# A change to a kernel

A Trainium2 kernel in raw Bass. Each change is traced through the code before it is run; then its result is given, and at the end why.

## The inputs

From the reference program:

~~~python
D_MODEL = 1024
BATCH = 1
SEQ = 256
DEPTH = 4
N_MIXERS = 3
N_RET_LAYERS = (DEPTH + 2) // 3
N_CONV_LAYERS = (DEPTH + 1) // 3
N_ATTN_LAYERS = DEPTH // 3
RET_QK_DIM = 256
RET_HEADS = D_MODEL // RET_QK_DIM
RET_V_DIM = 2 * RET_QK_DIM
RET_CHUNK = 128
RET_ROPE_BASE = 10000.0
RET_QK_WIDTH = RET_HEADS * RET_QK_DIM
RET_V_WIDTH = RET_HEADS * RET_V_DIM
RET_IN_WIDTH = 2 * RET_QK_WIDTH + 2 * RET_V_WIDTH
CONV_WIDTH = 31
CONV_PAD = (CONV_WIDTH - 1) // 2
ATTN_HEAD_DIM = 64
ATTN_HEADS = D_MODEL // ATTN_HEAD_DIM
DILATION_GROUPS = ((128, 1), (512, 4), (2048, 16))
N_ATTN_GROUPS = len(DILATION_GROUPS)
ATTN_IN_WIDTH = N_ATTN_GROUPS * 3 * ATTN_HEADS * ATTN_HEAD_DIM
ROPE_THETA = 500000.0
ROT_DIM = ATTN_HEAD_DIM // 4
FFN_HIDDEN = -(-8 * D_MODEL // (3 * 256)) * 256
RMS_EPS = 1e-6
LN_EPS = 1e-5
MASK_VALUE = -1e30
DEPTH_2 = 2
N_META = 16
EPS = 1e-6
A_HEADS = 4
A_WIDTH = D_MODEL
A_HEAD_DIM = A_WIDTH // A_HEADS
A_CHUNK = 64
B_WIDTH = D_MODEL
B_BLOCKS = 8
def setup_inputs(seed=0):
    out = dict(first_inputs(seed))
    for name, value in second_inputs(seed + 1).items():
        if name != "x":
            out[name + "_2"] = value
    return out
def setup_inputs(seed=0):
    import zlib
    import numpy as np
    out = dict(_drawn_inputs(seed))
    spreads = {}
    factors = {'mlstm_norm_2': 4.501,
     'lru_conv_b_2': 8.0,
     'lru_b_r_2': 200.0,
     'lru_b_i_2': 64.0,
     'c_lambda_2': 8.0,
     'c_subln_2': 20.739,
     'norm_mlp_2': 2.836,
     'lru_w_r_2': 3.277}
    for name, (base, spread) in spreads.items():
        noise = np.random.default_rng([zlib.crc32(name.encode()), seed]).standard_normal(out[name].shape)
        drawn = base * np.exp(spread * noise) if base else spread * noise
        out[name] = __import__('jax').numpy.asarray(drawn.astype(out[name].dtype))
    for name, factor in factors.items():
        out[name] = (out[name] * factor).astype(out[name].dtype)
    return out
~~~

## The kernel

This version passes the check below. Parts that the changes do not touch are left out, as marked.

~~~python
from contextlib import ExitStack
import math
import concourse.bass as bass
from concourse import mybir
import numpy as np
F32 = mybir.dt.float32
F32R = mybir.dt.float32r
ALU = mybir.AluOpType
ACT = mybir.ActivationFunctionType
AX = mybir.AxisListType.X
P = 128
D = 1024
DC = D // P
S1 = 256
META = 16
# ... lines 16 to 18 left out
RET_HEADS, RET_QK, RET_V = 4, 256, 512
# ... lines 20 to 37 left out
SLOTS = 4
SUB = 4
SUBS = 4
SLOT_TILES = 11
class Phase:
    def __init__(self, name, units, tiles=8, upo=1, pairs=False, body=0):
        self.name, self.units, self.tiles, self.upo, self.pairs = name, units, tiles, upo, pairs
        self.outs = units // upo
        self.body = body or max(SLOTS, 2 * upo)
        self.slots = next(n for n in (4, 3) if self.body % n == 0)
        self.sps = -(-tiles // SUB)
        self.subs = next(n for n in (4, 6) if self.body * self.sps % n == 0)
def plan():
    seq = []
    for layer in range(DEPTH):
# ... lines 53 to 64 left out
    loads, split = [0] * SLOTS, [0] * SLOTS
    for ph, after in zip(seq, seq[1:] + [None]):
        ph.out0, ph.pair0, ph.sub0, ph.after = out, pair, sub, after
        ph.chunkwise = ph.name.startswith("ffn_in")
        if after:
            after.before = ph
        ph.loads0, ph.split0 = list(loads), list(split)
# ... lines 72 to 82 left out
    first, second = {}, {}
# ... lines 84 to 87 left out
    half = 8
# ... lines 89 to 135 left out
        return np.ascontiguousarray(np.concatenate(list(parts.values()), 1), dtype=np.float32), where
# ... lines 137 to 150 left out
def build(nc, dram, out, const_at):
    at_a, at_b, at_c = const_at
    phases = plan()
    ph = {x.name: x for x in phases}
    with ExitStack() as ctx:
# ... lines 156 to 162 left out
        w_hi = [sbr(f"weights_hi{s}", [P, SUB, P]) for s in range(SUBS)]
        w_lo = [sbr(f"weights_lo{s}", [P, SUB, P]) for s in range(SUBS)]
# ... lines 165 to 178 left out
        rstd = sb("rstd", [P, S2])
# ... lines 180 to 187 left out
        PS = ctx.enter_context(nc.psum_tensor("acc", [P, 8, 512], F32))
# ... lines 189 to 193 left out
        proj1 = chunks(arena, 0, 48, S1)
        proj1_r = chunks(arena_r, 0, 48, S1)
# ... lines 196 to 203 left out
        part = chunks(arena, 24576, 2, S2)
# ... lines 205 to 214 left out
        ident, mean, ones, swap = const("ident"), const("mean"), const("ones"), const("swap")
# ... lines 216 to 224 left out
        split_ready = sem("split_ready")
        sub_multiplied = sem("sub_multiplied")
# ... lines 227 to 231 left out
        scaled = sem("post_scaled")
        out_evacuated = sem("out_evacuated")
# ... lines 234 to 237 left out
        squares_ready = sem("squares_ready")
        sum_ready = sem("sum_ready")
        rstd_ready = sem("rstd_ready")
# ... lines 241 to 249 left out
        FREE_BANKS, FREE_PAIRS, FREE_SUBS = 4, 2, 4
        def multiplied(phase, units):
            return units * phase.sps + (FREE_SUBS + phase.sub0)
        def evacuated(phase, n=None):
            return FREE_BANKS + phase.out0 + (phase.outs if n is None else n)
# ... lines 255 to 262 left out
        def spread(row, n):
            return row.unsqueeze(1).to_broadcast((row.shape[0], n, row.shape[1]))
# ... lines 265 to 267 left out
        ret_decay = region(arena, 64 * S1, RET_HEADS, 512)
        ret_p = region(arena, 72 * S1, 2, 512)
        ret_exp = region(arena, 72 * S1, 4, 512)
        ret_sq = region(arena, 76 * S1, 4, S1)
        ret_o = region(arena, 80 * S1, 4, S1)
        ret_hi = [proj1_r[:, 32 + n, :] for n in range(16)]
        ret_lo = [proj1_r[:, (2 * (n // 4) + n % 2) + (8 if n % 4 >= 2 else 0), :] for n in range(16)]
# ... lines 275 to 330 left out
        lam_s = chunks(arena, 64 * S2, 1, 2 * C_QK + 8)[:, 0, :]
        neg_lam = small[:, 30:31]
        subln = small[:, 31:32]
# ... lines 334 to 340 stand in the diff
        ab_sem = sems("ab_", "gate_sums log_in log_ready rows_ready floor_in floor_ready turned cols_ready v_turned "
                             "v_ready run_ready shifted w_ready scores_ready p_ready num_ready den_abs h_ready "
                             "squares_ready sum_ready rstd_ready mixed")
# ... lines 344 to 346 left out
        att_rounded, c_scaled, c_rounded = sem("att_rounded"), sem("c_output_scaled"), sem("c_output_rounded")
        c_sem = sems("c_", "lam_in lam_exp rotated roped v_staged v_turned v_ready scores_ready max_ready p_ready "
                           "pd_ready p_turned pt_ready o_ready squares_ready sum_ready rstd_ready mixed")
# ... lines 350 to 355 stand in the diff
        @block.sync
        def _(sp):
# ... lines 358 to 361 left out
            def load(phase, slot, unit):
                n = phase.tiles * P
                sp.dma_start(raw[slot][:, 0:phase.tiles, :].rearrange("p k f -> p (k f)"),
                             dram[phase.name][unit, :, 0:n]).then_inc(weights_loaded[slot], 16)
            for phase in phases:
                for s in range(phase.slots):
                    if phase.split0[s]:
                        sp.wait_ge(split_ready, phase.split0[s])
                    load(phase, s, s)
                with sp.Fori(1, phase.units // phase.slots) as i:
                    for s in range(phase.slots):
                        sp.wait_ge(split_ready, i * (phase.slots * phase.sps) + (phase.sub0 + (s - phase.slots + 1) * phase.sps))
# ... lines 374 to 397 left out
        def _(pe):
            def product(acc, hi, lo, src, first, last):
                src_hi, src_lo = src
                nc.tensor.matmul(acc, hi, src_hi, start=first, stop=False)
                nc.tensor.matmul(acc, hi, src_lo, start=False, stop=False)
                return nc.tensor.matmul(acc, lo, src_hi, start=False, stop=last)
            def multiply(phase, i, u, acc, src, ready=None):
                for k in range(phase.tiles):
                    kk = (u % phase.upo) * phase.tiles + k
                    sub = u * phase.sps + k // SUB
                    if k % SUB == 0:
                        pe.wait_ge(split_ready, i * (phase.body * phase.sps) + (phase.sub0 + sub + 1))
                    if ready:
                        pe.wait_ge(*ready(kk))
                    last = product(acc, w_hi[sub % phase.subs][:, k % SUB, :], w_lo[sub % phase.subs][:, k % SUB, :], src(kk),
# ... lines 413 to 422 stand in the diff
                            if u % 2 == 0:
                                pe.wait_ge(free, i * (body // 2) + (first_free + u // 2))
# ... lines 425 to 433 stand in the diff
                    pe.wait_ge(squares_ready, first + c + 1)
                    nc.tensor.matmul(PS[:, 4, 0:n], mean, sq[:, c % 4, 0:n], start=(c == 0), stop=(c == DC - 1))\
                        .then_inc(square_summed, 1)
            def post_sum(k, n, phase=None):
                chunks_added = DC if phase is None else DC - 1
# ... lines 439 to 443 left out
                last.then_inc(sum_ready, 1)
            def gated_pairs(phase, layer, src, ready):
                first = DC * (2 * layer + 1)
                for c in range(DC):
                    pe.wait_ge(split_ready, phase.sub0 + c + 1)
# ... lines 449 to 452 left out
                    last.then_inc(sub_multiplied, 1)
                def turn(i, again):
                    for u in range(phase.body):
# ... lines 456 to 460 left out
                        if not again and u == 0:
                            pe.wait_ge(square_summed, FREE_SQUARES + first + DC)
                            nc.tensor.matmul(PS[:, 3, 0:S1], mean, square_sum, start=True, stop=True).then_inc(mean_ready, 1)
# ... lines 464 to 502 stand in the diff
                    for u in range(phase.body):
                        g = u // 4
                        if u % 4 == 0:
                            pe.wait_ge(out_evacuated, i * (2 * groups) + (FREE_BANKS + phase.out0 + 2 * g - 2))
                        for s in range(phase.sps):
                            k = (u % 4) * phase.sps + s
                            sub = u * phase.sps + s
                            pe.wait_ge(split_ready, i * (phase.body * phase.sps) + (phase.sub0 + sub + 1))
# ... lines 511 to 513 left out
                            for t in range(2):
                                acc = PS[:, 2 * g + t, :]
# ... lines 516 to 519 left out
                            last.then_inc(sub_multiplied, 1)
            def conv(src, ready):
                C = conv_sem
# ... lines 523 to 553 left out
            def attention(src, ready):
# ... lines 555 to 570 left out
                def scores(i, it):
                    if it == 0:
                        pe.wait_ge(A["roped"], i * 3)
                    tile = slice(it * P, (it + 1) * P)
                    for g, (keys, at) in enumerate(((slice(0, S1), 0), (tile, S1), (tile, S1 + P))):
                        for e in range(2):
                            rows = slice(64 * e, 64 * e + 64)
                            last = nc.tensor.matmul(PS[:, 2 + 2 * it + e, at:at + keys.stop - keys.start],
                                                    att_q[rows, g, tile], att_k[rows, g, keys], start=True, stop=True)
                    last.then_inc(A["scores_ready"], 1)
# ... lines 581 to 774 left out
                                nc.tensor.matmul(PS[:, 5, 0:S2], mean, c_sq, start=True, stop=True).then_inc(A["sum_ready"], 1)
# ... lines 776 to 799 left out
            pe.sem_inc(sub_multiplied, FREE_SUBS)
# ... lines 801 to 804 left out
            def hidden(hi, lo, name):
                return (lambda k: (hi[:, k, :], lo[:, k, :])), (lambda k: (part_lo, hidden0[name] + k + 1))
            for layer in range(DEPTH):
                norm_sum(4 * layer, S1)
                src, ready = normed(2 * layer, S1)
                if layer % 3 == 0:
# ... lines 811 to 820 stand in the diff
                                  lambda k: (conv_sem["split"], k + 1))
                else:
                    attention(src, ready)
                    dense_outputs(ph["att_out"], lambda k: (att_hi[:, k, :], att_lo[:, k, :]), S1,
# ... lines 825 to 853 left out
        def _(act):
            chain = [0]
            def step(ins):
                chain[0] += 1
                ins.then_inc(act_chain, 1)
                act.wait_ge(act_chain, chain[0])
            def split_part(phase, i, u, j):
                slot = u % phase.slots
                n = min(SUB, phase.tiles - j * SUB)
                sub = u * phase.sps + j
                if j == 0:
                    act.wait_ge(weights_loaded[slot], i * (16 * phase.body // phase.slots)
                                + 16 * (phase.loads0[slot] + u // phase.slots + 1))
                act.wait_ge(sub_multiplied, i * (phase.body * phase.sps) + (phase.sub0 + sub + 1))
                nc.scalar.activation(w_hi[sub % phase.subs][:, 0:n, :], raw[slot][:, j * SUB:j * SUB + n, :], ACT.Copy)\
                    .then_inc(hi_ready, 1)
# ... lines 870 to 878 stand in the diff
                for u in range(phase.body):
                    if u + 1 < phase.body:
                        split(phase, turns - 1, u + 1)
                    elif phase.after:
# ... lines 883 to 886 left out
            def wait_unit(phase, i, u):
                act.wait_ge(sub_multiplied, i * (phase.body * phase.sps) + multiplied(phase, u + 1))
            def evacuate(phase, dst, n, func=ACT.Copy):
                def unit(i, u):
                    wait_unit(phase, i, u)
                    nc.scalar.activation(dst[:, i * phase.body + u, 0:n], PS[:, u % SLOTS, 0:n], func).then_inc(out_evacuated, 1)
                stream(phase, unit)
            def evacuate_values(j, phase):
                groups = phase.body // 4
                def unit(i, u):
                    g = u // 4
                    if j == 0 and u % 4 == 1:
                        act.wait_ge(ret_sem["exponent_ready"], 4)
                        nc.scalar.activation(ret_decay[:, i * groups + g, :], ret_exp[:, i * groups + g, :], ACT.Exp)\
                            .then_inc(ret_sem["decay_ready"], 1)
# ... lines 902 to 904 left out
                    act.wait_ge(ret_sem["roped"], 8 * j + 8)
                    for t in range(2):
# ... lines 907 to 927 stand in the diff
                    for u in range(phase.body):
                        if u + 1 < phase.body or not last:
                            split(phase, i, u + 1)
                        elif phase.after:
# ... lines 932 to 941 left out
            def square_h(k, phase, scaled_by=None, number=0):
                per = phase.body // phase.upo
                def unit(i, u):
                    if u % phase.upo < phase.upo - 1:
                        return
                    o = u // phase.upo
                    act.wait_ge(out_evacuated, i * per + evacuated(phase, o + 1))
                    act.wait_ge(y_added, i * per + (FREE_SQUARES - per + DC * post_index(k) + o + 1))
                    nc.scalar.activation(sq[:, o, :], h[:, i * per + o, :], ACT.Square).then_inc(y_squared, 1)
                    if scaled_by:
                        weight, col = scaled_by
                        nc.scalar.activation(xn_hi[S2][:, :, :][:, bass.ds(i * per + o, 1), :].rearrange("p c t -> p (c t)"),
                                             h[:, i * per + o, :], ACT.Copy,
                                             scale=param(weight, col, DC)[:, bass.ds(i * per + o, 1)]).then_inc(xh_ready, 1)
# ... lines 956 to 987 left out
            def gated_pairs(phase, layer):
# ... lines 989 to 991 left out
                def rounded(i, q, slot):
                    act.wait_ge(pair_done, i * 2 + (FREE_PAIRS + phase.pair0 + q + 1))
                    nc.scalar.activation(hid_hi[:, i * 2 + q, :], ffn_part[:, slot, :], ACT.Copy).then_inc(part_hi, 1)
# ... lines 995 to 1006 left out
                turns = phase.units // phase.body
# ... lines 1008 to 1024 left out
                turn(turns - 1, phase.after)
                rounded(turns - 1, 1, 1)
            def decay():
# ... lines 1028 to 1046 stand in the diff
                    q = u // 2
                    if u % 2 == 0:
                        wait_unit(phase, i, u)
                        nc.scalar.activation(silu[:, q, 0:S1], PS[:, u, 0:S1], ACT.Sigmoid,
                                             bias=param("conv_b_in", DC, DC)[:, bass.ds(i * 2 + q, 1)]).then_inc(gate_ready, 1)
# ... lines 1052 to 1058 left out
            def conv():
                C = conv_sem
                act.wait_ge(C["centered"], 1)
                nc.scalar.activation(conv_sq[:, :, :], conv_acc[:, :, :], ACT.Square).then_inc(C["squares_ready"], 1)
# ... lines 1063 to 1066 left out
                for c in range(DC):
                    nc.scalar.activation(conv_mix[:, c, :], conv_sq[:, c, :], ACT.Silu, bias=param("conv_ln_b", c),
                                         scale=param("conv_ln_g", c)).then_inc(C["mixed"], 1)
            def attention():
# ... lines 1071 to 1073 left out
                def exp(i, u):
                    act.wait_ge(A["max_ready"], i * 4 + (u - 3))
                    nc.scalar.activation(att_p[:, u % 2, :], att_s[:, u % 2, :], ACT.Exp, bias=att_max[:, u % 2, 1:2],
                                         scale=0.125, accum_out=att_den[:, u % 2:u % 2 + 1]).then_inc(A["p_ready"], 1)
                def scale_o(i, u):
# ... lines 1079 to 1081 left out
                    nc.scalar.activation(att_o[:, it, e * 64:(e + 1) * 64], PS[:, 7, S1 + u * 64:S1 + (u + 1) * 64], ACT.Copy,
                                         scale=att_rden[:, u % 2:u % 2 + 1]).then_inc(A["o_scaled"], 1)
# ... lines 1084 to 1187 left out
                def unit(i, u):
                    wait_unit(phase, i, u)
                    act.wait_ge(part_ready, i * phase.body + (hidden0[phase.name] - DEPTH * FFN + u + 1))
                    nc.scalar.activation(silu[:, u % 2, :], PS[:, u % SLOTS, 0:S2], ACT.Relu).then_inc(out_evacuated, 1)
# ... lines 1192 to 1254 left out
            for layer in range(DEPTH):
                if layer == 0:
                    step(nc.scalar.activation(lg, param("decay", 0, 16), ACT.Exp))
                    nc.scalar.activation(lg, lg, ACT.Ln, bias=one, scale=-1.0).then_inc(ret_sem["lg_ready"], 1)
# ... lines 1259 to 1262 left out
                if layer % 3 == 0:
                    j = layer // 3
                    evacuate(ph[f"ret_qk{layer}"], proj1, S1)
                    evacuate_values(j, ph[f"ret_v{layer}"])
# ... lines 1267 to 1274 stand in the diff
                    exp_tables()
                    conv()
                    exp_tables()
                    evacuate_y(4 * layer + 1, ph["conv_out"], bias="conv_b_out")
# ... lines 1279 to 1313 left out
        def _(dve):
            chain = [0]
            def step(ins):
                chain[0] += 1
                ins.then_inc(dve_chain, 1)
                dve.wait_ge(dve_chain, chain[0])
            stt = nc.vector.scalar_tensor_tensor
            def split_part(phase, i, u, j):
                slot = u % phase.slots
                n = min(SUB, phase.tiles - j * SUB)
                sub = u * phase.sps + j
                dve.wait_ge(hi_ready, i * (phase.body * phase.sps) + (phase.sub0 + sub + 1))
                nc.vector.tensor_tensor(w_lo[sub % phase.subs][:, 0:n, :], raw[slot][:, j * SUB:j * SUB + n, :],
                                        w_hi[sub % phase.subs][:, 0:n, :].bitcast(F32), ALU.subtract).then_inc(split_ready, 1)
# ... lines 1328 to 1336 stand in the diff
                            unit(i, u)
                for u in range(phase.body):
                    if u + 1 < phase.body:
                        split(phase, turns - 1, u + 1)
# ... lines 1341 to 1346 left out
            def wait_unit(phase, i, u):
                dve.wait_ge(sub_multiplied, i * (phase.body * phase.sps) + multiplied(phase, u + 1))
            def pre_norm(k, number, src, n, weight, col, residues=False):
                dve.wait_ge(rstd_ready, k + 1)
                def rest(c):
                    dve.wait_ge(xh_ready, DC * number + c + 1)
                    nc.vector.tensor_tensor(xn_lo[n][:, c, :], xt[:, c % 4, 0:n], xn_hi[n][:, c, :].bitcast(F32), ALU.subtract)\
                        .then_inc(x_split, 1)
                for c in range(DC):
                    if c >= 4:
                        dve.wait_ge(x_split, DC * number + c - 3)
                    out, value, scale = xt[:, c % 4, 0:n], src[:, c, 0:n], rstd[:, 0:n]
                    if residues:
                        out, value, scale = in_residues(out), by_residue(value), by_residue(scale)
# ... lines 1361 to 1365 left out
            def stream_late(phase, unit):
                turns = phase.units // phase.body
                def turn(i, first, last=False):
                    for u in range(phase.body):
# ... lines 1370 to 1375 left out
                        elif not first:
                            unit(i - 1, phase.body - 1)
                turn(0, True)
                with dve.Fori(1, turns - 1) as i:
# ... lines 1380 to 1386 stand in the diff
                if k >= 16 or k % 4 == 1:
                    step(nc.vector.memset(ssum[:, 0:n], 0.0))
                def output(i, u):
                    if u % phase.upo < phase.upo - 1:
# ... lines 1391 to 1394 left out
                    if unit:
                        unit(i, u)
                    dve.wait_ge(y_squared, i * per + (DC * post_index(k) + o + 1))
                    dve.wait_ge(y_added, i * per + (FREE_SQUARES + DC * post_index(k) + o))
# ... lines 1399 to 1405 stand in the diff
                def scale(c):
                    stt(y[:, c, 0:S1], y[:, c, 0:S1], param("norm_w", col + c), rstd[:, 0:S1], ALU.mult, ALU.mult).then_inc(scaled, 1)
                def rest(c):
                    dve.wait_ge(xh_ready, DC * number + c + 1)
                    stt(xn_lo[S1][:, c, :], x[:, c, :], param("norm_w", col + DC + c), xn_hi[S1][:, c, :].bitcast(F32),
                        ALU.mult, ALU.subtract).then_inc(x_split, 1)
                def add(c):
                    dve.wait_ge(scaled, posts + c + 1)
                    nc.vector.tensor_tensor(x[:, c, :], x[:, c, :], y[:, c, 0:S1], ALU.add).then_inc(x_ready, 1)
                split_part(phase, 0, 1, 1)
                dve.wait_ge(rstd_ready, k + 1)
# ... lines 1417 to 1438 left out
            def add_to_h(k, phase, scaled_by=None, number=0, factor=False):
                banks = SLOTS if phase.upo == 1 else 2
                per = phase.body // phase.upo
                def unit(i, u):
# ... lines 1443 to 1454 left out
                def rest(i, u):
                    o = u // phase.upo
                    m = i * per + o
                    weight, col = scaled_by
                    dve.wait_ge(xh_ready, i * per + (DC * number + o + 1))
                    stt(xn_lo[S2][:, bass.ds(m, 1), :].rearrange("p c t -> p (c t)"), h[:, m, :],
                        param(weight, col, DC)[:, bass.ds(m, 1)],
                        xn_hi[S2][:, bass.ds(m, 1), :].rearrange("p c t -> p (c t)").bitcast(F32), ALU.mult, ALU.subtract)\
                        .then_inc(x_split, 1)
# ... lines 1464 to 1468 left out
            def gated_pairs(phase, layer):
# ... lines 1470 to 1474 left out
                def rest(i, q, slot):
                    m = i * 2 + q
                    dve.wait_ge(part_hi, i * 2 + (FFN * layer + q + 1))
                    nc.vector.tensor_tensor(hid_lo[:, m, :], ffn_part[:, slot, :], hid_hi[:, m, :].bitcast(F32), ALU.subtract)\
                        .then_inc(part_lo, 1)
# ... lines 1480 to 1526 left out
            def square_relu(phase):
                first = hidden0[phase.name]
                def unit(i, u):
                    dve.wait_ge(out_evacuated, i * phase.body + evacuated(phase, u + 1))
                    nc.vector.tensor_tensor(part[:, u % 2, :], silu[:, u % 2, :], silu[:, u % 2, :], ALU.mult).then_inc(part_ready, 1)
                    dve.wait_ge(part_ready, i * phase.body + (first - DEPTH * FFN + u + 3))
                    m = i * phase.body + u
                    split_hidden(mlp_hi[:, m, :], mlp_lo[:, m, :], part[:, u % 2, :], i * phase.body, u, first)
                stream(phase, unit)
            def exponents(j):
                after, before = const("after"), const("before")
# ... lines 1538 to 1546 left out
            def rotate(j, phase):
                R = ret_sem
# ... lines 1549 to 1553 left out
                def begin(m, parity):
# ... lines 1555 to 1559 left out
                def end(m, parity):
                    x1, x2, t = parts(m, parity)
                    nc.vector.tensor_tensor(t[:, 2, :], x2, cos, ALU.mult).then_inc(R["half_rotated"], 1)
                    dve.wait_ge(R["half_rotated"], m * 2 + (16 * j + 2))
                    nc.vector.tensor_tensor(x1, t[:, 0, :], t[:, 1, :], ALU.subtract)
                    nc.vector.tensor_tensor(x2, t[:, 2, :], t[:, 3, :], ALU.add).then_inc(R["roped"], 1)
# ... lines 1566 to 1574 left out
                turns = phase.units // phase.body
                turn(0, True)
                with dve.Fori(1, turns - 1) as i:
                    turn(i, False)
# ... lines 1579 to 1612 stand in the diff
                mine = range(PE_TAPS, CONV_TAPS)
                half = len(mine) // 2
                def product(i, q):
                    u = 2 * q + 1
                    wait_unit(phase, i, u)
                    dve.wait_ge(gate_ready, i * 2 + (phase.pair0 + q + 1))
                    stt(conv_u[:, i * 2 + q, CONV_PAD:CONV_PAD + S1], PS[:, u, 0:S1],
                        param("conv_b_in", 0, DC)[:, bass.ds(i * 2 + q, 1)], silu[:, q, 0:S1], ALU.add, ALU.mult).then_inc(pair_done, 1)
                def taps(m, parity, numbers):
                    dve.wait_ge(pair_done, m + (FREE_PAIRS + phase.pair0 + 1))
                    for n in numbers:
                        w = param("conv_w_dw", 0, DC * CONV_TAPS)[:, bass.ds(m * CONV_TAPS + mine[n], 1)]
                        u = conv_u[:, m, mine[n]:mine[n] + S1]
                        acc = conv_odd[:, parity, :] if n % 2 else conv_acc[:, m, :]
# ... lines 1627 to 1654 left out
                turns = phase.units // phase.body
# ... lines 1656 to 1670 left out
                nc.vector.tensor_tensor(conv_sq, conv_acc, spread(rstd[:, 0:S1], DC), ALU.mult).then_inc(C["scaled"], 1)
# ... lines 1672 to 1794 left out
                def gated(hd):
                    for c in range(2):
                        last = nc.vector.tensor_tensor(ab_hh[:, c, :], ab_den[:, 1, :], PS[:, 3 + c, 0:S2], ALU.mult)
                    step(last)
                    nc.vector.tensor_tensor(ab_hh, ab_hh, proj2[:, 24 + 2 * hd:26 + 2 * hd, :], ALU.mult).then_inc(A["h_ready"], 1)
# ... lines 1800 to 1930 left out
                    nc.vector.tensor_tensor(c_k, c_k, c_t[:, 1, :], ALU.add).then_inc(A["roped"], 1)
# ... lines 1932 to 1999 left out
            def final_norm():
                dve.wait_ge(rstd_ready, 21)
                for c in range(DC):
                    stt(y[:, c, :], h[:, c, :], param("norm_final", c), rstd[:, :], ALU.mult, ALU.mult).then_inc(final_ready, 1)
# ... lines 2004 to 2009 left out
            stt(lam_t[:, 0, :], lam, -1.0, lam, ALU.mult, ALU.min).then_inc(lru_sem["lam_ready"], 1)
            for layer in range(DEPTH):
                j = layer // 3
                if layer == 0:
                    exponents(0)
                    split(phases[0], 0, 0)
                pre_norm(4 * layer, 2 * layer, x, S1, "norm_w", (4 * layer) * DC, layer % 3 == 2)
# ... lines 2017 to 2025 stand in the diff
                else:
                    attention()
                    sum_squares(4 * layer + 1, ph["att_out"], S1)
# ... lines 2029 to 2047 left out
def kernel(**inputs):
# ... lines 2049 to 2053 left out
    def units(w, halves=1):
        k, m = w.shape
        t = k // P // halves
        return np.ascontiguousarray(w.reshape(halves, t, P, m // P, P).transpose(3, 0, 2, 1, 4).reshape(m // P * halves, P, t * P))
    def interleaved(w):
# ... lines 2059 to 2064 stand in the diff
    (const_a, at_a), (const_b, at_b), (const_c, at_c) = constants()
    arrays = {"const_a": const_a, "const_b": const_b, "const_c": const_c}
    arrays["x"] = np.ascontiguousarray(a["x"][0].T.reshape(DC, P, S1).transpose(1, 0, 2))
    arrays["meta"] = np.ascontiguousarray(a["meta_tokens_2"].T.reshape(DC, P, META).transpose(1, 0, 2))
    for layer in range(DEPTH):
        j = layer // 3
        if layer % 3 == 0:
            u = units(a["ret_w_in"][j])
            arrays[f"ret_qk{layer}"] = np.ascontiguousarray(u[:16])
# ... lines 2074 to 2080 stand in the diff
            arrays["conv_out"] = units(a["conv_w_out"][0])
        else:
            u = units(a["attn_w_in"][0]).reshape(3, 3, DC, P, D)
# ... lines 2084 to 2099 left out
    for layer in range(2):
# ... lines 2101 to 2128 left out
~~~

## The check

Each version is built for the chip and then run in the instruction-level simulator with its race detector on. The run must end, and the outputs must be finite and agree with the reference within bounds. A version can fail by a data race, a semaphore race, a deadlock, NaN or inf, wrong values, a read of memory that it has not written, or a refusal by the build. The simulator fills memory that was never written with NaN and refuses most reads of bytes that still belong to an earlier tile. The race detector takes semaphore waits and drains, with what follows from them, as order. Queue order serves between TensorE's matmuls and transposes, except in the row-tile case below; on another engine it does not order a compute instruction's write after an earlier compute instruction's read, whatever the distance. It also counts as data races, when nothing orders them, two engines on one PSUM bank and 32-partition quadrant, reads included; two matmuls from different row tiles of one tiling mode into one bank and quadrant; and two Pool instructions in which different Q7 cores both read or both write the same 16 partitions, the cores being counted from each operand's start partition. A wait on an engine's compute instruction covers its earlier compute instructions. Most reads of SBUF or PSUM bytes last written under another tensor's name are refused, padding included.

## Change 1, to the kernel above

~~~diff
--- before.py
+++ after.py
@@ -334,7 +334,7 @@
         def sems(prefix, names):
             return {n: sem(prefix + n) for n in names.split()}
         ret_sem = sems("ret_", "lg_ready exponent_ready decay_ready half_rotated roped scores_ready p_ready "
-                               "o_ready squares_ready sum_ready rstd_ready gated split")
+                               "o_ready squares_ready squares_added sum_ready rstd_ready gated scaled rounded split")
         conv_sem = sems("conv_", "diag_ready taps_summed tapped folded acc_ready mean_ready centered squares_ready var_ready rstd_ready scaled mixed split")
         att_sem = sems("att_", "rotated roped v_staged v_turned v_ready scores_ready max_ready p_ready den_ready "
                                "p_turned pt_ready o_ready o_scaled o_turned mixed")
@@ -350,6 +350,8 @@
         FREE_SQUARES = 4
         hidden0 = {f"ffn_in{n}": FFN * n for n in range(DEPTH)}
         hidden0.update({f"mlp_in{n}": DEPTH * FFN + MLP * n for n in range(2)})
+        def ret_split(j, k):
+            return 7 * j + (k // 4 + 1 if k < 12 else k - 8)
         def post_index(k):
             return k // 2 if k < 16 else k - 9
         block = ctx.enter_context(nc.Block())
@@ -413,10 +415,10 @@
                                    kk == 0, kk == phase.upo * phase.tiles - 1)
                     if k % SUB == SUB - 1 or k == phase.tiles - 1:
                         last.then_inc(sub_multiplied, 1)
-            def dense(phase, src, n, free, first_free, ready):
+            def dense(phase, src, n, free, first_free, ready, begin=0):
                 body = phase.body
                 banks = SLOTS if phase.upo == 1 else 2
-                with pe.Fori(0, phase.units // body) as i:
+                with pe.Fori(begin, phase.units // body) as i:
                     for u in range(body):
                         o = u // phase.upo
                         if phase.pairs:
@@ -425,9 +427,9 @@
                         elif u % phase.upo == 0:
                             pe.wait_ge(free, i * (body // phase.upo) + (first_free + o))
                         multiply(phase, i, u, PS[:, o % banks, 0:n], src, ready if u < phase.upo else None)
-            def dense_outputs(phase, src, n, ready):
+            def dense_outputs(phase, src, n, ready, begin=0):
                 banks = SLOTS if phase.upo == 1 else 2
-                dense(phase, src, n, out_evacuated, FREE_BANKS + phase.out0 - banks + 1, ready)
+                dense(phase, src, n, out_evacuated, FREE_BANKS + phase.out0 - banks + 1, ready, begin)
             def norm_sum(k, n):
                 first = DC * (k // 2)
                 for c in range(DC):
@@ -464,39 +466,60 @@
                 turn(1, False)
                 with pe.Fori(2, phase.units // phase.body) as i:
                     turn(i, True)
+            def ret_scores(j, hd):
+                pe.wait_ge(ret_sem["roped"], 8 * j + 8)
+                acc = PS[:, 4 + hd % 2, :]
+                for kt in range(2):
+                    for c in range(2):
+                        last = nc.tensor.matmul(acc[:, kt * S1:(kt + 1) * S1],
+                                                proj1[:, 8 + 2 * hd + c, kt * P:(kt + 1) * P], proj1[:, 2 * hd + c, :],
+                                                start=(c == 0), stop=(c == 1))
+                last.then_inc(ret_sem["scores_ready"], 1)
             def retention(j, layer):
-                g_end = evacuated(ph[f"ret_g{layer}"])
                 R = ret_sem
-                pe.wait_ge(R["roped"], 8 * j + 8)
-                pe.wait_ge(out_evacuated, g_end)
-                def scores(hd):
-                    acc = PS[:, 4 + hd % 2, :]
-                    for kt in range(2):
-                        for c in range(2):
-                            last = nc.tensor.matmul(acc[:, kt * S1:(kt + 1) * S1],
-                                                    proj1[:, 8 + 2 * hd + c, kt * P:(kt + 1) * P], proj1[:, 2 * hd + c, :],
-                                                    start=(c == 0), stop=(c == 1))
-                    last.then_inc(R["scores_ready"], 1)
-                scores(0)
-                for hd in range(RET_HEADS):
-                    n = 4 * j + hd
-                    pe.wait_ge(R["p_ready"], n + 1)
-                    if hd >= 2:
-                        pe.wait_ge(R["gated"], n - 1)
+                phase = ph[f"ret_out{layer}"]
+                pe.wait_ge(out_evacuated, evacuated(phase, 0))
+                def weigh(hd, half):
                     first = 6 if hd % 2 == 0 else 2
-                    for e in range(4):
+                    for e in range(2 * half, 2 * half + 2):
                         acc = PS[:, first + e // 2, (e % 2) * S1:(e % 2 + 1) * S1]
                         for kt in range(2):
                             last = nc.tensor.matmul(acc, ret_v[:, kt, hd * RET_V + e * P:hd * RET_V + (e + 1) * P],
                                                     ret_p[:, hd % 2, kt * S1:(kt + 1) * S1], start=(kt == 0), stop=(kt == 1))
-                    last.then_inc(R["o_ready"], 1)
-                    if hd + 1 < RET_HEADS:
-                        scores(hd + 1)
-                    pe.wait_ge(R["squares_ready"], n + 1)
-                    for e in range(4):
-                        last = nc.tensor.matmul(PS[:, hd % 2, 0:S1], mean, ret_sq[:, e, :], start=(e == 0), stop=(e == 3))
+                    if half:
+                        last.then_inc(R["o_ready"], 1)
+                def mean_square(hd):
+                    pe.wait_ge(R["squares_added"], 4 * j + hd + 1)
+                    for e in range(2):
+                        last = nc.tensor.matmul(PS[:, hd % 2, 0:S1], mean, ret_sq[:, e, :], start=(e == 0), stop=(e == 1))
                     last.then_inc(R["sum_ready"], 1)
-                pe.wait_ge(R["gated"], 4 * j + 3)
+                def part_output(sub, o, quarter):
+                    pe.wait_ge(split_ready, phase.sub0 + sub + 1)
+                    for k in range(SUB):
+                        pe.wait_ge(R["split"], ret_split(j, SUB * quarter + k))
+                        last = product(PS[:, 4 + o, 0:S1], w_hi[sub % phase.subs][:, k, :], w_lo[sub % phase.subs][:, k, :],
+                                       (ret_hi[SUB * quarter + k], ret_lo[SUB * quarter + k]),
+                                       quarter == k == 0, quarter == SUB - 1 and k == SUB - 1)
+                    last.then_inc(sub_multiplied, 1)
+                for hd in range(RET_HEADS):
+                    pe.wait_ge(R["p_ready"], 4 * j + hd + 1)
+                    if hd >= 2:
+                        pe.wait_ge(R["gated"], 4 * j + hd - 1)
+                    weigh(hd, 0)
+                    if hd:
+                        mean_square(hd - 1)
+                    weigh(hd, 1)
+                    if hd + 2 < RET_HEADS:
+                        ret_scores(j, hd + 2)
+                part_output(0, 0, 0)
+                part_output(1, 0, 1)
+                mean_square(RET_HEADS - 1)
+                part_output(2, 1, 0)
+                part_output(3, 1, 1)
+                part_output(4, 0, 2)
+                part_output(5, 1, 2)
+                part_output(6, 0, 3)
+                part_output(7, 1, 3)
             def ret_values(phase, src):
                 groups = phase.body // 4
                 with pe.Fori(0, phase.units // phase.body) as i:
@@ -811,10 +834,12 @@
                     j = layer // 3
                     dense_outputs(ph[f"ret_qk{layer}"], src, S1, ready)
                     ret_values(ph[f"ret_v{layer}"], src)
+                    ret_scores(j, 0)
+                    ret_scores(j, 1)
                     dense_outputs(ph[f"ret_g{layer}"], src, S1, ready)
                     retention(j, layer)
                     dense_outputs(ph[f"ret_out{layer}"], lambda k: (ret_hi[k], ret_lo[k]), S1,
-                                  lambda k: (ret_sem["split"], 4 * j + k // 4 + 1))
+                                  lambda k: (ret_sem["split"], ret_split(j, k)), 1)
                 elif layer % 3 == 1:
                     conv(src, ready)
                     dense_outputs(ph["conv_out"], lambda k: (conv_hi[:, k, :], conv_lo[:, k, :]), S1,
@@ -870,9 +895,9 @@
             def split(phase, i, u):
                 for j in range(phase.sps):
                     split_part(phase, i, u, j)
-            def stream(phase, unit):
+            def stream(phase, unit, begin=0):
                 turns = phase.units // phase.body
-                with act.Fori(0, turns - 1) as i:
+                with act.Fori(begin, turns - 1) as i:
                     for u in range(phase.body):
                         split(phase, i, u + 1)
                         unit(i, u)
@@ -907,21 +932,28 @@
                         nc.scalar.activation(ret_v_heads[:, t, i * groups + g, :], PS[:, 2 * g + t, :], ACT.Copy)\
                             .then_inc(out_evacuated, 1)
                 stream(phase, unit)
-            def evacuate_y(k, phase, bias=None):
+            def evacuate_y(k, phase, bias=None, ahead=False):
                 banks = SLOTS if phase.upo == 1 else 2
                 per = phase.body // phase.upo
-                def unit(i, u):
+                def unit(i, u, first_bank=0):
                     if u % phase.upo < phase.upo - 1:
                         return
                     o = u // phase.upo
-                    acc = PS[:, o % banks, 0:S1]
+                    acc = PS[:, first_bank + o % banks, 0:S1]
                     extra = {} if bias is None else {"bias": param(bias, 0, DC)[:, bass.ds(i * per + o, 1)]}
-                    wait_unit(phase, i, u)
+                    if first_bank:
+                        act.wait_ge(sub_multiplied, multiplied(phase, phase.body) + o - 1)
+                    else:
+                        wait_unit(phase, i, u)
                     act.wait_ge(y_added, i * per + (FREE_SQUARES - per + DC * post_index(k) + o + 1))
                     nc.scalar.activation(sq[:, o, 0:S1], acc, ACT.Square, **extra).then_inc(y_squared, 1)
                     nc.scalar.activation(y[:, i * per + o, 0:S1], acc, ACT.Copy if bias is None else ACT.Identity, **extra)\
                         .then_inc(out_evacuated, 1)
-                stream(phase, unit)
+                if ahead:
+                    split(phase, 1, 0)
+                    unit(0, 1, 4)
+                    unit(0, 3, 4)
+                stream(phase, unit, 1 if ahead else 0)
             def stream_late(phase, unit):
                 turns = phase.units // phase.body
                 def turn(i, first, last=False):
@@ -1028,19 +1060,35 @@
                 for hd in range(RET_HEADS):
                     act.wait_ge(ret_sem["exponent_ready"], 4 + hd + 1)
                     nc.scalar.activation(ret_decay[:, hd, :], ret_exp[:, hd, :], ACT.Exp).then_inc(ret_sem["decay_ready"], 1)
-            def retention(j):
+            def retention(j, phase):
                 R = ret_sem
+                def rounded(hd, e=None):
+                    before = 7 * j + hd
+                    act.wait_ge(R["scaled"], before + (e or 0) + 1)
+                    part = slice(0, 4) if e is None else slice(e, e + 1)
+                    nc.scalar.activation(proj1_r[:, 32 + 4 * hd:36 + 4 * hd, :][:, part, :], ret_o[:, part, :], ACT.Copy)\
+                        .then_inc(R["rounded"], 1)
                 for hd in range(RET_HEADS):
                     n = 4 * j + hd
                     first = 6 if hd % 2 == 0 else 2
                     act.wait_ge(R["o_ready"], n + 1)
                     nc.scalar.activation(ret_sq[:, :, :], PS[:, first:first + 2, :].rearrange("p b (e t) -> p (b e) t", t=S1),
                                          ACT.Square).then_inc(R["squares_ready"], 1)
+                    if hd:
+                        rounded(hd - 1)
+                    if hd == 3:
+                        split_part(phase, 0, 2, 0)
                     act.wait_ge(R["sum_ready"], n + 1)
                     step(nc.scalar.activation(lnv[:, 0:S1], PS[:, hd % 2, 0:S1], ACT.Ln, bias=rms_eps, scale=float(D) / RET_V))
-                    if hd >= 1:
-                        act.wait_ge(R["gated"], n)
                     nc.scalar.activation(rstd[:, 0:S1], lnv[:, 0:S1], ACT.Exp, scale=-0.5).then_inc(R["rstd_ready"], 1)
+                    if hd == 1:
+                        split(phase, 0, 1)
+                rounded(3, 0)
+                rounded(3, 1)
+                split_part(phase, 0, 2, 1)
+                rounded(3, 2)
+                rounded(3, 3)
+                split(phase, 0, 3)
             def conv_in(phase):
                 C = conv_sem
                 def unit(i, u):
@@ -1267,8 +1315,8 @@
                     nc.scalar.preload_act_table(ACT.Silu)
                     evacuate(ph[f"ret_g{layer}"], proj1[:, 32:48, :], S1, ACT.Silu)
                     exp_tables()
-                    retention(j)
-                    evacuate_y(4 * layer + 1, ph[f"ret_out{layer}"])
+                    retention(j, ph[f"ret_out{layer}"])
+                    evacuate_y(4 * layer + 1, ph[f"ret_out{layer}"], ahead=True)
                 elif layer % 3 == 1:
                     nc.scalar.preload_act_table(ACT.Sigmoid)
                     conv_in(ph["conv_in"])
@@ -1328,9 +1376,9 @@
             def split(phase, i, u):
                 for j in range(phase.sps):
                     split_part(phase, i, u, j)
-            def stream(phase, unit=None):
+            def stream(phase, unit=None, begin=0):
                 turns = phase.units // phase.body
-                with dve.Fori(0, turns - 1) as i:
+                with dve.Fori(begin, turns - 1) as i:
                     for u in range(phase.body):
                         split(phase, i, u + 1)
                         if unit:
@@ -1380,7 +1428,7 @@
                     turn(i, False)
                 turn(turns - 1, False, True)
                 unit(turns - 1, phase.body - 1)
-            def sum_squares(k, phase, n, unit=None, rest=None, late=False):
+            def sum_squares(k, phase, n, unit=None, rest=None, late=False, ahead=False):
                 per = phase.body // phase.upo
                 if post_index(k):
                     dve.wait_ge(sum_ready, post_index(k))
@@ -1399,7 +1447,15 @@
                     nc.vector.tensor_tensor(ssum[:, 0:n], ssum[:, 0:n], sq[:, o, 0:n], ALU.add).then_inc(y_added, 1)
                     if rest:
                         rest(i, u)
-                (stream_late if late and phase.upo > 1 else stream)(phase, output)
+                if ahead:
+                    split(phase, 1, 0)
+                    output(0, 1)
+                    output(0, 3)
+                    stream(phase, output, 1)
+                elif late and phase.upo > 1:
+                    stream_late(phase, output)
+                else:
+                    stream(phase, output)
             def split_residual(layer, phase):
                 k, number = 4 * layer + 1, 2 * layer + 1
                 posts, col = DC * (2 * layer), (4 * layer + 1) * DC
@@ -1579,34 +1635,67 @@
                 turn(turns - 1, False, phase.after)
                 end(2 * RET_HEADS - 1, 1)
                 dve.wait_ge(R["roped"], 8 * j + 8)
+            def decayed(j, hd):
+                dve.wait_ge(ret_sem["decay_ready"], 4 * j + 4)
+                dve.wait_ge(ret_sem["scores_ready"], 4 * j + hd + 1)
+                stt(ret_p[:, hd % 2, :], PS[:, 4 + hd % 2, :], RET_QK ** -0.5, ret_decay[:, hd, :], ALU.mult, ALU.mult)\
+                    .then_inc(ret_sem["p_ready"], 1)
             def retention(j, layer):
                 R = ret_sem
-                dve.wait_ge(R["decay_ready"], 4 * j + 4)
-                def decayed(hd):
-                    dve.wait_ge(R["scores_ready"], 4 * j + hd + 1)
-                    if hd >= 2:
-                        dve.wait_ge(R["o_ready"], 4 * j + hd - 1)
-                    stt(ret_p[:, hd % 2, :], PS[:, 4 + hd % 2, :], RET_QK ** -0.5, ret_decay[:, hd, :], ALU.mult, ALU.mult)\
-                        .then_inc(R["p_ready"], 1)
-                dve.wait_ge(out_evacuated, evacuated(ph[f"ret_g{layer}"]))
-                decayed(0)
-                for hd in range(RET_HEADS):
-                    if hd + 1 < RET_HEADS:
-                        decayed(hd + 1)
+                phase = ph[f"ret_out{layer}"]
+                first_split = 7 * j
+                def gated(hd):
                     first = 6 if hd % 2 == 0 else 2
+                    dve.wait_ge(R["squares_ready"], 4 * j + hd + 1)
+                    g = proj1[:, 32 + 4 * hd:36 + 4 * hd, :]
+                    nc.vector.tensor_tensor(g, g, PS[:, first:first + 2, :].rearrange("p b (e t) -> p (b e) t", t=S1), ALU.mult)\
+                        .then_inc(R["gated"], 1)
+                def added(hd):
+                    dve.wait_ge(R["squares_ready"], 4 * j + hd + 1)
+                    nc.vector.tensor_tensor(ret_sq[:, 0:2, :], ret_sq[:, 0:2, :], ret_sq[:, 2:4, :], ALU.add)\
+                        .then_inc(R["squares_added"], 1)
+                def scale(hd, e=None):
+                    part = slice(0, 4) if e is None else slice(e, e + 1)
+                    dve.wait_ge(R["gated"], 4 * j + hd + 1)
                     dve.wait_ge(R["rstd_ready"], 4 * j + hd + 1)
-                    g = proj1[:, 32 + 4 * hd:36 + 4 * hd, :]
-                    step(nc.vector.tensor_tensor(g, g, spread(rstd[:, 0:S1], 4), ALU.mult))
-                    nc.vector.tensor_tensor(ret_o, g, PS[:, first:first + 2, :].rearrange("p b (e t) -> p (b e) t", t=S1), ALU.mult)\
-                        .then_inc(R["gated"], 1)
-                    dve.wait_ge(R["gated"], 4 * j + hd + 1)
-                    hi = proj1_r[:, 32 + 4 * hd:36 + 4 * hd, :]
-                    step(nc.vector.tensor_copy(hi, ret_o))
+                    nc.vector.tensor_tensor(ret_o[:, part, :], proj1[:, 32 + 4 * hd:36 + 4 * hd, :][:, part, :],
+                                            spread(rstd[:, 0:S1], part.stop - part.start), ALU.mult).then_inc(R["scaled"], 1)
+                def rest(hd, e):
+                    lo = proj1_r[:, 8 * (e // 2) + 2 * hd + e % 2, :]
+                    return nc.vector.tensor_tensor(lo, ret_o[:, e, :], proj1[:, 32 + 4 * hd + e, :], ALU.subtract)
+                def rest_of_head(hd):
+                    dve.wait_ge(R["rounded"], first_split + hd + 1)
                     for n in range(2):
                         last = nc.vector.tensor_tensor(proj1_r[:, 8 * n + 2 * hd:8 * n + 2 * hd + 2, :], ret_o[:, 2 * n:2 * n + 2, :],
-                                                       hi[:, 2 * n:2 * n + 2, :].bitcast(F32), ALU.subtract)
+                                                       proj1[:, 32 + 4 * hd + 2 * n:34 + 4 * hd + 2 * n, :], ALU.subtract)
                     last.then_inc(R["split"], 1)
-                    dve.wait_ge(R["split"], 4 * j + hd + 1)
+                    dve.wait_ge(R["split"], first_split + hd + 1)
+                def rest_of_chunk(e):
+                    dve.wait_ge(R["rounded"], first_split + 3 + e + 1)
+                    rest(3, e).then_inc(R["split"], 1)
+                dve.wait_ge(out_evacuated, evacuated(phase, 0))
+                for hd in range(RET_HEADS):
+                    added(hd)
+                    gated(hd)
+                    if hd + 2 < RET_HEADS:
+                        decayed(j, hd + 2)
+                    if hd:
+                        rest_of_head(hd - 1)
+                    if hd < 3:
+                        scale(hd)
+                    if hd == 1:
+                        split(phase, 0, 1)
+                split_part(phase, 0, 2, 0)
+                scale(3, 0)
+                scale(3, 1)
+                rest_of_chunk(0)
+                split_part(phase, 0, 2, 1)
+                scale(3, 2)
+                rest_of_chunk(1)
+                scale(3, 3)
+                rest_of_chunk(2)
+                rest_of_chunk(3)
+                split(phase, 0, 3)
             def conv():
                 C = conv_sem
                 phase = ph["conv_in"]
@@ -2017,9 +2106,11 @@
                 if layer % 3 == 0:
                     rotate(j, ph[f"ret_qk{layer}"])
                     stream(ph[f"ret_v{layer}"])
+                    decayed(j, 0)
+                    decayed(j, 1)
                     stream(ph[f"ret_g{layer}"])
                     retention(j, layer)
-                    sum_squares(4 * layer + 1, ph[f"ret_out{layer}"], S1)
+                    sum_squares(4 * layer + 1, ph[f"ret_out{layer}"], S1, ahead=True)
                 elif layer % 3 == 1:
                     conv()
                     sum_squares(4 * layer + 1, ph["conv_out"], S1)
@@ -2059,6 +2150,11 @@
         u = units(w)
         n = u.shape[0] // 2
         return np.ascontiguousarray(np.stack([u[:n], u[n:]], 1).reshape(u.shape))
+    def by_heads(u):
+        quarters = u[:4].reshape(2, 2, P, 2, 4 * P).transpose(0, 1, 3, 2, 4).reshape(2, 4, P, 4 * P)
+        pairs = [(quarters[0, 0], quarters[0, 1]), (quarters[1, 0], quarters[1, 1]),
+                 (quarters[0, 2], quarters[1, 2]), (quarters[0, 3], quarters[1, 3])]
+        return np.concatenate([np.stack([np.concatenate(p, 1) for p in pairs]), u[4:]])
     def chunkwise(u):
         first = u[:4].reshape(4, P, DC, P).transpose(2, 1, 0, 3).reshape(4, 2, P, 4 * P)
         return np.concatenate([first.transpose(0, 2, 1, 3).reshape(4, P, DC * P), u[4:]])
@@ -2074,7 +2170,7 @@
             values = a["ret_w_in"][j][:, 2 * D:2 * D + RET_HEADS * RET_V].reshape(DC // 2, 2, P, RET_HEADS, RET_V)
             arrays[f"ret_v{layer}"] = np.ascontiguousarray(values.transpose(3, 0, 2, 1, 4).reshape(16, P, D))
             arrays[f"ret_g{layer}"] = np.ascontiguousarray(u[32:])
-            arrays[f"ret_out{layer}"] = units(a["ret_w_out"][j], 2)
+            arrays[f"ret_out{layer}"] = by_heads(units(a["ret_w_out"][j], 2))
         elif layer % 3 == 1:
             w = a["conv_w_in"][0]
             arrays["conv_in"] = interleaved(np.concatenate([w[:, D:], w[:, :D]], 1))
~~~

### Trace

1. Hunks in order.
 - Semaphores `squares_added`, `scaled`, `rounded` join `ret_sem`; `ret_split(j, k)` is new.
 - PE: `dense`/`dense_outputs` gain `begin`. `ret_scores` (banks 4/5) moves before `ret_g`. `retention` gains `weigh` (6/7 or 2/3), `mean_square` (0/1) and `part_output` (4/5). `ret_out` starts at turn 1.
 - ACT: `stream` gains `begin`, `evacuate_y` gains `ahead`, and `retention` rounds `ret_o` into `proj1_r` and splits units 1-3.
 - DVE: `stream` gains `begin`, `sum_squares` gains `ahead`, and `retention` is reordered; `decayed(0)` and `decayed(1)` move before `ret_g`.
 - Host: `by_heads` permutes the first four units of `ret_out`.

2. Counts. `scaled`, `rounded` and `split` each advance 3 (heads 0-2) + 4 (chunks of head 3) = 7 per j. `ret_split`: k=0→1, k=11→3, k=12→4, k=15→7, plus 7j. ACT waits `scaled` at `7*j + hd + (e or 0) + 1`: head 2 gives 3, (3,0) gives 4, (3,3) gives 7. DVE waits `rounded` at `first_split + hd + 1` and `first_split + 3 + e + 1`, the same numbers. These close.

3. Early scores. Do banks 4/5 meet `ret_values` or `ret_g`? `ret_values` uses `PS[:, 2 * g + t, :]`. Its wait allows two pending evacuations, as two groups in banks 0-3 need, though the body argument is left out. `ret_g` uses `o % banks`, 0-3. q and k are complete by `wait_ge(ret_sem["roped"], 8 * j + 8)`. `ret_g` output goes to chunks 32-47, scores read 0-15. Disjoint.

4. `ret_p` (72*S1, 4 S1 long) overlays `ret_exp`. `decayed` waits `decay_ready` at 4j+4, so ACT has read all four. Can that wait now block DVE before `ret_g` is split? For j=0, ACT issues the decays inside `evacuate_values`. For j=1 the call of `decay` is unseen, but the printed lines from `evacuate_values` through `preload_act_table(ACT.Silu)`, `evacuate(ret_g)` and `retention` contain none, so it comes earlier on ACT. No cycle there. `ret_sq` overlays the other half of `ret_exp`; the first Square waits `o_ready`, which follows `p_ready` and so `decay_ready`.

5. Head loop on PE.
 - hd=0: `p_ready` 1, weigh into 6/7, scores 2 into bank 4. The p_ready wait means `decayed(0)` has read bank 4.
 - hd=1: weigh half into 2/3, `mean_square(0)` after `squares_added` 1, other half, scores 3 into bank 5 after `p_ready` 2.
 - hd=2: `gated` ≥ 1 frees 6/7; `gated(0)` itself waits `squares_ready`, so ACT has also finished with them. hd=3: `gated` ≥ 2 frees 2/3.
 ACT Square and DVE `gated` share a bank but `squares_ready` separates them. `evacuated(phase, 0)` covers all `ret_g` evacuations before banks 0-3 are reused. Closed.

6. Can the loop deadlock? For hd 0-2, ACT at hd waits `sum_ready`, needing PE `weigh(hd+1, 0)`, which needs `p_ready` hd+2. `decayed(hd+1)` was issued in DVE iteration hd-1, or before `ret_g` for the first two. PE also needs `gated(hd-1)`, earlier on DVE. DVE `decayed(hd+2)` waits scores issued after `weigh(hd, 1)`, which `squares_ready` hd already implies PE reached. `rest_of_head(hd-1)` waits ACT rounding, issued right after Square(hd) and needing `scale(hd-1)`, already issued. All move.

7. Buffer reuse.
 - `ret_p[hd%2]`: `decayed(hd+2)` follows `squares_ready` hd, hence `o_ready` hd.
 - `ret_sq`: Square(hd) follows ACT's wait on `sum_ready` hd-1; PE waited `squares_added`, so DVE's reads are finished too.
 - `lnv` and `rstd`: the removed `gated` wait is replaced by `rounded(hd-1)` waiting `scaled`. DVE waited `rstd_ready` first, so the previous Exp has read `lnv` and DVE has read `rstd`.
 - `ret_o`: `scale(hd)` follows `dve.wait_ge(R["split"], ...)` of the previous head and its `rounded` wait. The head-3 chunks are separate.
 - `ret_lo` of a head covers its own q/k chunks 2hd, 2hd+1, 8+2hd, 9+2hd. DVE has seen that head's `scores_ready`. `rest` index `8*(e//2)+2*hd+e%2` equals the `ret_lo` list.
 - Banks 0/1 by `mean_square`: `squares_added` hd follows Square(hd), issued after ACT's `step` on the earlier Ln.

8. Names. ACT writes `proj1_r` and DVE now reads `proj1[:, 32 + 4 * hd + e, :]`, where it formerly read `hi...bitcast(F32)`. Is that another tensor's name? `arena_r` is defined in left-out lines. If it is a bitcast view the read is legal; if it is a separate handle over the same bytes it is refused. Nothing printed shows a second tensor; this stays an open risk. Order is supplied by `rounded`.

9. Arithmetic. `added` sums e=0+2 and 1+3, then two matmuls with `mean` add the rest: the same total. Gate times o, then times rstd, is the same product as before, in another order.

10. `ret_out` turn 0. The printed upo-style uses give two units per output, body 4, sps 2: eight subs. `part_output` order is (o,quarter) = 00,01,10,11,02,12,03,13. `by_heads`: `reshape(2, 2, P, 2, 4*P)` is (output, half, row, quarter in half, columns), so `quarters[o, q]`; the pairs give 00,01 | 10,11 | 02,12 | 03,13. Equal. Quarter q is k=4q..4q+3, head q.
 Banks 4/5 were last read by `decayed(2)` and `decayed(3)`, and PE waited `p_ready` 4j+3 and 4j+4. The two open accumulations are in different banks, so by the Trainium skill's PSUM page one group's start clears only its own bank. The start is at quarter 0, k 0 for each o, the stop at 3, 3.

11. Splits against products. Subs 2,3 need `sub0+3`, `sub0+4`, met by the four free credits and `ret_g`. Sub 4 (ACT at hd=3, before `sum_ready`) needs `sub0+5`, product 0, which needs only `split` 1 and unit 0. PE issues products 0 and 1 before `mean_square(3)`; product 1 needs `split` 2, done in DVE iteration 2. Sub 5 needs product 1. Products 2,3 use unit 1, split at hd=1 by both engines. Sub 6 and 7 need products 2 and 3. Product 5 needs DVE `split_part(phase, 0, 2, 1)`, after `rest_of_chunk(0)`, itself after `rounded(3, 0)`. Product 6 needs `split` 7, all four chunks, with no return dependency. ACT and DVE take subs in the same order 2..7, so `hi_ready` and `split_ready` keep their meaning.

12. Hand-over. Both engines run `split(phase, 1, 0)`: subs 8, 9 need products 4, 5. Loader for i=1, s=0 waits `sub0+2`. ACT `unit(0, 1, 4)` waits `multiplied(phase, 4) + 0 - 1` = sub0+11, seven products; product 6 completes output 0. `unit(0, 3, 4)` waits sub0+12, all eight. The stream from 1 then splits (1,1) onward; last-turn code is unchanged. PE turn 1, o=0 waits `out_evacuated` 2+4+out0-2+1 = out0+5, one real evacuation of this phase, which follows ACT's Ln on banks 0 and 1. DVE `output(0, 1)`, `output(0, 3)` match the two `y_squared` increments.

13. Weighing. Every new wait has a reachable increment and every reuse is ordered. Riskiest is the read of rounded chunks through `proj1`, ordered by `dve.wait_ge(R["rounded"], ...)`, with only the alias definition unseen. The forecast is a pass.

Verdict before the run: it passes the check (chance of passing: 84 in 100).

### Result

The version read memory that it had not written, or went out of bounds.

~~~text
RuntimeError: Attempt to read data for sbuf tensor arena_49 (id: 35) accessed memory that's potentially conflicting with
  - arena_r_50 (line 187, 
~~~

## Trying a fix

Step 8 names the fault as an open risk: the read tensor `arena_49` (id 35) is what `proj1` views, and `arena_r_50` is the separate name under which ACT's `rounded` writes. Both `rest` and `rest_of_head` must read `proj1_r` with `.bitcast(F32)`, as the old code did.

~~~diff
--- before.py
+++ after.py
@@ -1663,10 +1663,11 @@
                 def rest(hd, e):
                     lo = proj1_r[:, 8 * (e // 2) + 2 * hd + e % 2, :]
-                    return nc.vector.tensor_tensor(lo, ret_o[:, e, :], proj1[:, 32 + 4 * hd + e, :], ALU.subtract)
+                    return nc.vector.tensor_tensor(lo, ret_o[:, e, :], proj1_r[:, 32 + 4 * hd + e, :].bitcast(F32), ALU.subtract)
                 def rest_of_head(hd):
                     dve.wait_ge(R["rounded"], first_split + hd + 1)
                     for n in range(2):
                         last = nc.vector.tensor_tensor(proj1_r[:, 8 * n + 2 * hd:8 * n + 2 * hd + 2, :], ret_o[:, 2 * n:2 * n + 2, :],
-                                                       proj1[:, 32 + 4 * hd + 2 * n:34 + 4 * hd + 2 * n, :], ALU.subtract)
+                                                       proj1_r[:, 32 + 4 * hd + 2 * n:34 + 4 * hd + 2 * n, :].bitcast(F32),
+                                                       ALU.subtract)
                     last.then_inc(R["split"], 1)
                     dve.wait_ge(R["split"], first_split + hd + 1)
~~~

Both reads now use the name that ACT wrote under, over the same chunks and with the same `rounded` waits. Gated values are still written and read through `proj1` before rounding, and `product` reads `proj1_r`. No count or allocation changes. The remaining risk is a second fault that this refusal hid, in the early scores, the banks 4 and 5 or the unit order; the recount finds none, so a pass is likely. Chance of passing: 87 in 100.

The patched version passed the check.

The pass confirms that the refused read was one of these two; neither edit was tested alone, and the message as printed does not say which read it met. The patched version, not run on a chip, reads the same bytes in the same order, so the patch only quiets the check and gives up no part of the change. "as the old code did" holds for the whole-head read only: `rest` is new with the change. The printed lines show no other such read.

## Why change 1 failed

The rule stands under "The check": "Most reads of SBUF or PSUM bytes last written under another tensor's name are refused, padding included". Before the change DVE both wrote the high parts and read them back through `hi`, a slice of `proj1_r`, so one name served both.

The waits on `R["rounded"]` already order these reads. On a chip an operand is a start address with steps and counts, as the Trainium skill's SBUF page says, so the name does not reach it.

The trace in hindsight. Step 8 asked the right question of the right line, "Is that another tensor's name?", and then closed it with "Nothing printed shows a second tensor; this stays an open risk". Printed lines point to one: `proj1 = chunks(arena, 0, 48, S1)` and `proj1_r = chunks(arena_r, 0, 48, S1)` use two names, though the left-out definitions could still have made one a view of the other. The removed line was further evidence: it read `hi[:, 2 * n:2 * n + 2, :].bitcast(F32)` with `hi` taken from `proj1_r`. Other readers of rounded data do likewise, as in `xn_hi[n][:, c, :].bitcast(F32)` and `hid_hi[:, m, :].bitcast(F32)`. That habit is a reason to suspect that the F32 name is not allowed there. Step 13 then called this read the riskiest, leaned on its semaphore order, and still forecast a pass.

The patched version keeps the change's waits and counts as they were, and it passed.

To carry over. When a change moves a write or a read between two tensor names over the same bytes, such as `proj1` and `proj1_r`, check that each read uses the name of the last writer, with a bitcast where the read needs another dtype. A semaphore wait does not satisfy that rule.
